# A change to a kernel

A Trainium2 kernel in raw Bass. Each change is traced through the code before it is run; then its result is given, and at the end why.

## The inputs

From the reference program:

~~~python
D_MODEL = 1024
BATCH = 1
SEQ = 256
DEPTH = 1
D_FF = 2816
PLE_DIM = 256
HG_HEADS = 4
HG_KDIM = 128
HG_VDIM = 128
HG_FDIM = HG_HEADS * HG_KDIM
HG_WIDTH = HG_HEADS * HG_VDIM
CHUNK = 64
MLA_HEADS = 4
Q_LORA = 256
KV_LORA = 128
NOPE_DIM = 128
ROPE_DIM = 64
V_DIM = 128
QK_DIM = NOPE_DIM + ROPE_DIM
MLA_WIDTH = MLA_HEADS * V_DIM
QBLOCK = 128
ROPE_THETA = 10000.0
MIX_WIDTH = HG_WIDTH + MLA_WIDTH
IN_SIZES = (HG_FDIM, HG_FDIM, HG_WIDTH, HG_WIDTH, Q_LORA, KV_LORA, ROPE_DIM)
IN_WIDTH = sum(IN_SIZES)
EPS = 1e-6
POOL_GROUPS = 4
POOL_WINDOWS = (2, 4, 8, 16)
POOL_GROUP_W = 128
POOL_W = POOL_GROUPS * POOL_GROUP_W
POOL_OUT_GROUP_W = D_MODEL // POOL_GROUPS
ATTN_HEADS = 16
HEAD_DIM = 64
ATTN_W = ATTN_HEADS * HEAD_DIM
Q_BLOCK = 128
N_BRANCH = 2
IN_W = POOL_W + 3 * ATTN_W + ATTN_HEADS + N_BRANCH * D_MODEL
PEER_HEADS = 8
N_KEYS = 128
N_EXPERTS = N_KEYS * N_KEYS
PEER_HALF = 128
PEER_KEY_DIM = 2 * PEER_HALF
PEER_TOPK = 16
TOK_CHUNK = 128
N_MOD = 6
def setup_inputs(seed=0):
    out = dict(first_inputs(seed))
    for name, value in second_inputs(seed + 1).items():
        if name != "x":
            out[name + "_2"] = value
    return out
def setup_inputs(seed=0):
    import zlib
    import numpy as np
    out = dict(_drawn_inputs(seed))
    spreads = {}
    factors = {'ln_ffn1': 4.16,
     'ln_mix': 2.889,
     'hg_out_norm': 4.942,
     'q_a_norm': 8.0,
     'kv_a_norm': 7.815,
     'ln_ffn2': 5.098,
     'ln_ple': 64.0,
     'norm1_g_2': 4.739,
     'pool_scale_2': 6.008,
     'norm2_g_2': 31.832,
     'final_g_2': 7.905}
    for name, (base, spread) in spreads.items():
        noise = np.random.default_rng([zlib.crc32(name.encode()), seed]).standard_normal(out[name].shape)
        drawn = base * np.exp(spread * noise) if base else spread * noise
        out[name] = __import__('jax').numpy.asarray(drawn.astype(out[name].dtype))
    for name, factor in factors.items():
        out[name] = (out[name] * factor).astype(out[name].dtype)
    return out
~~~

## The kernel

This version passes the check below. Parts that the changes do not touch are left out, as marked.

~~~python
from contextlib import ExitStack
import numpy as np
import concourse.bass as bass
from concourse import mybir
P = 128
T = 256
TB = T // P
D = 1024
C = D // P
FF = 2816
FC = FF // P
FB = FF // T
HH = 4
ROPE = 64
QK = 128 + ROPE
AH = 16
AD = 64
PH = 8
NK = 128
TK = 16
EPS = 1e-6
# ... lines 22 to 27 stand in the diff
RV = 8
UB = 4
UNITS = PH * TB
ARENA = 20400
AHEAD = 2
F32 = mybir.dt.float32
I32 = mybir.dt.int32
U32 = mybir.dt.uint32
ALU = mybir.AluOpType
# ... lines 37 to 44 stand in the diff
S_FFN2 = S_OUT + 4
S_DOWN2 = S_FFN2 + 2 * FB
S_PLE = S_DOWN2 + C
S_IN2 = S_PLE + 4
N_IN2 = 22
# ... lines 50 to 52 left out
def columns(widths):
    at, out = 0, {}
    for name, width in widths:
        out[name] = (at, at + width)
        at += width
    return out, at
VEC, N_VEC = columns([("ffn1", C), ("mix", C), ("ffn2", C), ("ple", C), ("final1", C), ("norm1", C),
                      ("norm2", C), ("pool_scale", C), ("hg_norm", HH), ("q_a", 2), ("kv_a", 1),
                      ("lb", 2 * HH), ("c", C), ("b_mod", 6 * C), ("b_f", 1)])
CON, N_CON = columns([("ident", P), ("swap", ROPE), ("causal", 2 * P), ("iota", TK), ("inv_freq", 1),
                      ("is_value", 1), ("not_value", 1), ("sel_q", AH), ("sel_k", AH)])
SMALL, N_SMALL = columns([("w_q_up", 2 * HH * QK), ("w_kv_up", HH * 2 * P), ("w_ple", 2 * D),
                          ("w_pool", 4 * T)])
class Chain:
    def __init__(self, eng, sem, apart):
        self.eng, self.sem, self.waited, self.n, self.turn = eng, sem, apart, 0, 0
# ... lines 69 to 74 left out
    def apart(self):
        self.eng.sem_inc(self.waited, 1)
    def loop(self, i, per):
        self.turn, self.start, self.per = i * per, self.n, per
    def end(self, turns):
        assert self.n - self.start == self.per, (self.n - self.start, self.per)
        self.n, self.turn = self.start + turns * self.per, 0
def program(nc, a, out):
    with ExitStack() as ctx:
        sems = {}
        def S(name):
            if name not in sems:
                sems[name] = ctx.enter_context(nc.semaphore(name))
            return sems[name]
        def sb(name, shape, dt=F32):
            return ctx.enter_context(nc.sbuf_tensor(name, shape, dt))
        ps = ctx.enter_context(nc.psum_tensor("ps", [P, 8, 512], F32))
        ring = sb("ring", [P, RING, SLOT22])
        vec = sb("vec", [P, N_VEC])
        con = sb("con", [P, N_CON])
        small = sb("small", [P, N_SMALL])
# ... lines 96 to 100 left out
        nrm = sb("nrm", [P, C, T])
        sq = sb("sq", [P, C, T])
        ones = sb("ones", [P, P])
# ... lines 104 to 108 left out
        mod = sb("mod", [P, 6 * C])
# ... lines 110 to 117 left out
        def carve(widths):
            at, views = 0, {}
            for name, width in widths:
                views[name] = arena[:, at:at + width]
                at += width
            assert at <= ARENA, at
            return views
        def heads(ap, n):
            return ap.rearrange("p (h t) -> p h t", h=n)
        def V(name, j=0, n=1):
            lo = VEC[name][0] + j
            return vec[:, lo:lo + n]
        def K(name, rows=P):
            lo, hi = CON[name]
            return con[0:rows, lo:hi]
        ident = K("ident")
        w_q_up = small[:, slice(*SMALL["w_q_up"])].rearrange("p (k n) -> p k n", k=2)
# ... lines 135 to 141 stand in the diff
                   ("qn", 1024), ("kn", 1024), ("va", 1024), ("pr", 1536), ("prT", 1536),
                   ("st", 64)])
        hq, hk, hqf = heads(m["q"], HH), heads(m["k"], HH), heads(m["qf"], HH)
        scT = m["sc"].rearrange("p (h b t) -> p h b t", h=HH, b=TB)
        sc7 = heads(m["sc7"], HH)
        hv = m["v"].rearrange("p (b n) -> p b n", b=TB)
        hg, ho = heads(m["g"], HH), heads(m["o"], HH)
        csq, osq, ostd = sq[:, 0:3, :], sq[:, 0:HH, :], sq[:, HH:C, :]
        cq, cqn = heads(m["cq"], 3), heads(m["cqn"], 3)
        xr, rot, rt = (heads(x, HH + 1) for x in (m["xr"], m["rot"], m["prT"][:, 0:(HH + 1) * T]))
        qn, kn = heads(m["qn"], HH), heads(m["kn"], HH)
        va = m["va"].rearrange("p (b n) -> p b n", b=TB)
        mixed = nrm
        s = carve([("qp", AH * T), ("kp", AH * T), ("v", TB * D), ("ga", C * T), ("gb", C * T),
                   ("pool", 4 * T), ("pr", 1536), ("prT", 1536), ("st", 64), ("f", 6 * T)])
        qp, kp = heads(s["qp"], AH), heads(s["kp"], AH)
        v2 = s["v"].rearrange("p (b n) -> p b n", b=TB)
        ga, gb, o2 = heads(s["ga"], C), heads(s["gb"], C), sq
        at = 0
        for name, groups in (("up", 4), ("s1", 4), ("s2", 3), ("s4", 2), ("s8", 1)):
            s[name] = small[:, at:at + groups * 272]
            at += groups * 272
        up, s1, s2, s4, s8 = (s[x].rearrange("p (g t) -> p g t", t=272) for x in ("up", "s1", "s2", "s4", "s8"))
        pooled = heads(s["pool"], 4)
        fl = heads(s["f"], 6)
        e = carve([("qT", 4 * T), ("U", RU * D), ("V", RV * D), ("junk", D), ("wk", 3 * 256), ("oh", 2 * 256), ("vals", UB * 64), ("sel", 32),
                   ("few", UB * 96)])
        qT = heads(e["qT"], 4)
        h2 = sq[:, :, :].rearrange("p c t -> p (c t)").rearrange("p (b n) -> p b n", b=TB)
        gtrow, fgrow = small[:, PH * 512:PH * 512 + D], lev_mask[:, :, :].rearrange("p l t -> p (l t)").bitcast(F32)
        gtb = inv_count[:, :, :].rearrange("p g t -> p (g t)").rearrange("p (c t) -> p c t", c=C)
        ubuf, vbuf = heads(e["U"], RU), heads(e["V"], RV)
        diag = nrm[:, :, :].rearrange("p c t -> p (c t)").rearrange("p (k t) -> p k t", k=TK)
        scores = small[:, 0:PH * 512].rearrange("p (h b n) -> p h b n", h=PH, b=TB)
        def pair(r):
            return ps[:, r, :].rearrange("p (t n) -> p t n", t=2)
        def slot8(r):
            return ring[:, r, 0:SLOT8].rearrange("p (k n) -> p k n", k=C)
        def slot22(r):
            return ring[:, r, :].rearrange("p (k n) -> p k n", k=FC)
        block = ctx.enter_context(nc.Block())
        @block.sync
        def _(sp):
            def load(src, at, slot, turn=0, free=True):
                r = slot % RING
# ... lines 187 to 194 stand in the diff
                    for j in range(RING):
                        load(src, i * RING + (at + j), slot + j, i * RING)
                for j in range(turns * RING, n):
# ... lines 198 to 206 stand in the diff
            stream(a["w22"], C, S_DOWN2, C)
            stream(a["w8"], at, S_PLE, S_END - S_PLE)
            for b in range(TB):
                sp.wait_ge(S("out_ready"), b + 1)
                sp.dma_start(out[b * P:(b + 1) * P, :], ubuf[:, b, :]).then_inc(S("stored"), 16)
            sp.wait_ge(S("stored"), 16 * TB)
        @block.tensor
        def _(pe):
            mm = nc.tensor.matmul
            def begin(slot, turn=0):
                pe.wait_ge(S(f"landed{slot % RING}"), turn * 4 + 16 * (slot // RING + 1))
                if slot >= RING:
                    pe.wait_ge(S("banks_freed"), turn + (slot - RING + 1))
            def features(slot, x, turn=0, n_at=None, tiles=((0, P), (P, P))):
                r = slot % RING
                begin(slot, turn)
                for t, (lo, width) in enumerate(tiles):
                    for k in range(C):
                        if n_at is not None and t == 0:
                            pe.wait_ge(S("normed"), n_at + k + 1)
                        last = mm(pair(r)[0:width, t, :], slot8(r)[:, k, lo:lo + width], x[:, k, :],
                                  start=(k == 0), stop=(k == C - 1))
                last.then_inc(S("slots_done"), 1)
            def tokens(slot, x):
                r = slot % RING
                begin(slot)
                for b in range(TB):
                    for k in range(C):
# ... lines 235 to 248 stand in the diff
                    pe.wait_ge(S("std_ready"), m)
                last = mm(ps[:, 4, 0:T], ones[:, :], sq[:, c, :], start=(c == 0), stop=(c == C - 1))
                if c == C - 1:
                    last.then_inc(S("sum_ready"), 1)
            def down(slot, m):
                for j in range(C):
                    r = (slot + j) % RING
                    begin(slot + j)
                    if j == 0:
                        pe.wait_ge(S("banks_freed"), slot)
                    for k in range(FC):
                        last = mm(ps[:, r, 0:T], slot22(r)[:, k, :], gu[:, k, :],
                                  start=(k == 0), stop=(k == FC - 1))
                    last.then_inc(S("slots_done"), 1)
                    if j >= 2:
                        square_sum(m, j - 2)
                square_sum(m, C - 2)
                square_sum(m, C - 1)
            def residual(slot, x, m, extra=None):
                for j in range(4):
                    features(slot + j, x)
                    if extra:
# ... lines 271 to 285 left out
            def values(n, value, probs):
# ... lines 287 to 289 left out
                for b in range(TB):
                    for hd in range(4):
                        at = 512 + hd * T + b * P
                        last = nc.tensor.transpose(ps[:, 6 + b, hd * P:(hd + 1) * P], probs[:, at:at + P], ident)
# ... lines 294 to 296 left out
                    pe.wait_ge(S("attended_read"), n)
                for hd in range(4):
                    last = value(hd)
                last.then_inc(S("attended"), 1)
            pe.wait_ge(S("constants"), 2)
# ... lines 302 to 318 stand in the diff
                    pe.wait_ge(S("std_ready"), 2)
                else:
                    pe.wait_ge(S("level_read"), n)
                for hd in range(HH):
                    for b in range(TB):
                        at = slice(b * P, (b + 1) * P)
                        last = mm(ps[:, 4 + hd // 2, (hd % 2 * 2 + b) * P:(hd % 2 * 2 + b + 1) * P],
                                  k[:, hd, at], q[:, hd, at], start=True, stop=True)
# ... lines 327 to 331 left out
            def latent_sums():
                pe.wait_ge(S("latent_squared"), 2)
                to = latent(0)
                mm(to[:, 0, :], ones[:, :], csq[:, 0, :], start=True, stop=False)
                mm(to[:, 0, :], ones[:, :], csq[:, 1, :], start=False, stop=True)
                mm(to[:, 1, :], ones[:, :], csq[:, 2, :], start=True, stop=True).then_inc(S("latent_ready"), 1)
            def q_up(n):
                to = latent(n)
# ... lines 340 to 342 left out
                for j in range(2):
                    hd = (n - 1) % 2 * 2 + j
                    for k in range(2):
                        last = mm(to[0:width, j, :], w_q_up[:, k, hd * QK + off:hd * QK + off + width],
                                  cqn[:, k, :], start=(k == 0), stop=(k == 1))
                last.then_inc(S("latent_ready"), 1)
            def k_up(n):
                to = latent(n)
                if n == 5:
                    pe.wait_ge(S("latent_normed"), 2)
                for j in range(2):
                    last = mm(to[:, j, :], w_kv_up[:, (n - 5) * 2 + j, 0:P], cqn[:, 2, :], start=True, stop=True)
                last.then_inc(S("latent_ready"), 1)
            def v_up(n):
                to = latent(n)
                b = n - 7
                mm(to.rearrange("p t n -> p (t n)"), cqn[:, 2, b * P:(b + 1) * P], w_kv_up[:, :, P:2 * P],
                   start=True, stop=True).then_inc(S("latent_ready"), 1)
            def swapped(n):
                to = latent(n)
# ... lines 363 to 368 left out
                mm(to.rearrange("p t n -> p (t n)")[0:ROPE, 0:width], K("swap", ROPE),
                   xr[0:ROPE, j:j + width // T, :], start=True, stop=True).then_inc(S("latent_ready"), 1)
            features(S_IN, nrm, n_at=C)
            features(S_IN + 1, nrm)
            features(S_IN + 2, nrm)
            features(S_IN + 3, nrm)
# ... lines 375 to 405 left out
            for hd in range(HH):
                to = ps[:, 6 + hd // 2, (hd % 2) * T:(hd % 2 + 1) * T]
# ... lines 408 to 418 left out
            def mla_score(hd, b, to):
                at, upto = slice(b * P, (b + 1) * P), (b + 1) * P
                mm(to, qn[:, hd, at], kn[:, hd, 0:upto], start=True, stop=False)
                return mm(to, rot[0:ROPE, hd, at], rot[0:ROPE, HH, 0:upto], start=False, stop=True)
            def mla_value(hd):
                to = ps[:, 5 + hd // 2, (hd % 2) * T:(hd % 2 + 1) * T]
# ... lines 425 to 435 left out
            turns = (2 * FB) // RING
# ... lines 437 to 469 left out
            def fa_value(group):
                def value(hd):
                    head = 4 * group + hd
                    rows = slice((hd % 2) * AD, (hd % 2 + 1) * AD)
                    to = ps[rows, 4, (hd // 2) * T:(hd // 2 + 1) * T]
# ... lines 475 to 481 left out
            pe.wait_ge(S("banks_freed"), S_IN2 + 12)
# ... lines 483 to 544 left out
            def weigh(j, k, turn):
                acc = 4 + 2 * (j % TB)
                g = j * TK + k
                pe.wait_ge(S("diagonals"), turn * TK + (g + 1))
                pe.wait_ge(S(f"v_landed{g % RV}"), turn * (TK * 16 // RV) + 16 * (g // RV + 1))
# ... lines 550 to 553 left out
            pe.wait_ge(S("banks_freed"), S_END)
# ... lines 555 to 559 left out
            with pe.Fori(0, UNITS // UB) as i:
                for j in range(UB):
                    for k in range(TK):
                        weigh(j, k, i * UB)
        @block.scalar
        def _(act):
# ... lines 566 to 568 left out
            act.dma_start(vec[:, :], a["vec"]).then_inc(S("vec_landed"), 16)
            act.dma_start(con[:, :], a["con"]).then_inc(S("vec_landed"), 16)
# ... lines 571 to 573 left out
            act.dma_start(small[:, :], a["small"]).then_inc(S("small_landed"), 16)
# ... lines 575 to 580 left out
            def square(m, c):
# ... lines 582 to 585 left out
                elif m in (1, 3):
                    act.wait_ge(S("banks_freed"), {1: S_DOWN1, 3: S_DOWN2}[m] + c + 1)
                else:
                    act.wait_ge(S("banks_freed"), {2: S_OUT, 4: S_PLE, 6: S_OUT2}[m] + c // 2 + 1)
# ... lines 590 to 592 left out
            def root(m):
                act.wait_ge(S("sum_ready"), m + 1)
                fn(std[:, 0, :], ps[:, 4, 0:T], ACT.Sqrt, bias=eps[:, 0:1], scale=1.0 / D).then_inc(S("std_ready"), 1)
            def shift(m, first):
                for c in range(C):
                    act.wait_ge(S("scaled"), (m - 5) * C + c + 1)
                    fn(nrm[:, c, :], nrm[:, c, :], ACT.Identity, bias=mod[:, first + c:first + c + 1]
# ... lines 600 to 606 left out
            own(fn(sin[:, :], ang[:, 0, :], ACT.Sin))
            fn(cos[:, :], ang[:, 0, :], ACT.Sin, scale=0.5).then_inc(S("sines"), 1)
            root(0)
            def gate(slot, width, turn=0, first=False):
                act.wait_ge(S("slots_done"), turn + (slot + 1))
# ... lines 612 to 620 stand in the diff
            def copied(slot, *ins):
                ins[-1].then_inc(S("banks_freed"), 1)
            act.wait_ge(S("banks_freed"), S_IN)
            for j in range(2):
                act.wait_ge(S("slots_done"), S_IN + j + 1)
                fn(heads(m["b1"], HH)[:, 2 * j:2 * j + 2, :], pair((S_IN + j) % RING), ACT.Sigmoid)
                copied(S_IN + j, fn(hk[:, 2 * j:2 * j + 2, :], pair((S_IN + j) % RING), ACT.Sigmoid, scale=-1.0))
            for j in range(2):
                act.wait_ge(S("slots_done"), S_IN + j + 3)
                copied(S_IN + 2 + j, fn(hq[:, 2 * j:2 * j + 2, :], pair((S_IN + 2 + j) % RING), ACT.Copy))
            act.wait_ge(S("slots_done"), S_IN + 5)
            copied(S_IN + 4, fn(cq[:, 0:2, :], pair((S_IN + 4) % RING), ACT.Copy))
            act.wait_ge(S("banks_freed"), S_IN + 5)
            fn(csq[:, 0:2, :], cq[:, 0:2, :], ACT.Square).then_inc(S("latent_squared"), 1)
            act.wait_ge(S("slots_done"), S_IN + 6)
# ... lines 636 to 638 left out
            def values_out(j):
                act.wait_ge(S("slots_done"), S_IN + 7 + j)
                copied(S_IN + 6 + j, fn(hv[:, :, j * T:(j + 1) * T], pair((S_IN + 6 + j) % RING), ACT.Copy))
            def latent_out(n, to, rows=P):
                act.wait_ge(S("latent_ready"), n + 1)
                src = ps[0:rows, 6 + n % 2, :]
                fn(to, src if len(to.shape) == 2 else src.rearrange("p (t n) -> p t n", t=2), ACT.Copy
# ... lines 646 to 655 left out
            def out_gate(j):
                act.wait_ge(S("slots_done"), S_IN + 9 + j)
# ... lines 658 to 690 left out
            for j in range(4):
                act.wait_ge(S("slots_done"), S_PLE + j + 1)
                if j:
                    act.wait_ge(S("banks_freed"), S_PLE + j)
# ... lines 695 to 709 left out
            act.wait_ge(S("banks_freed"), S_IN2)
            for dst, base in ((qp, S_IN2), (kp, S_IN2 + 4)):
                for j in range(4):
                    act.wait_ge(S("slots_done"), base + j + 1)
                    src = pair((base + j) % RING)
                    fn(dst[0:AD, 4 * j:4 * j + 4:2, :], src[0:AD, :, :], ACT.Copy)
                    copied(base + j, fn(dst[AD:P, 4 * j + 1:4 * j + 4:2, :], src[AD:P, :, :], ACT.Copy))
            for j in range(4):
                act.wait_ge(S("slots_done"), S_IN2 + 8 + j + 1)
                copied(S_IN2 + 8 + j, fn(v2[:, :, j * T:(j + 1) * T], pair((S_IN2 + 8 + j) % RING), ACT.Copy))
            def in2_out(j):
                slot = S_IN2 + 12 + j
                act.wait_ge(S("slots_done"), slot + 1)
                if j < 2:
                    copied(slot, fn(up[:, 2 * j:2 * j + 2, 16:16 + T], pair(slot % RING), ACT.Copy))
                else:
                    to = ga if j < 6 else gb
                    c = (j - 2) % 4 * 2
                    copied(slot, fn(to[:, c:c + 2, :], pair(slot % RING), ACT.Sigmoid))
# ... lines 729 to 742 left out
            def turned_out(to):
                nonlocal turned
                act.wait_ge(S("turned"), turned + 1)
                fn(to, ps[:, 5 + turned % 2, :], ACT.Copy).then_inc(S("turned_copied"), 1)
                turned += 1
            for hd in range(PH):
                r = (S_PQ + hd) % RING
                act.wait_ge(S("slots_done"), S_PQ + hd + 1)
                if hd == 0:
                    act.wait_ge(S("banks_freed"), S_PQ)
# ... lines 753 to 761 left out
                fn(scores[:, hd, :, :].rearrange("p b n -> p (b n)"), ps[:, r, :], ACT.Copy
                   ).then_inc(S("banks_freed"), 1)
# ... lines 764 to 772 left out
                   ).then_inc(S("gates_exp"), 1)
            def activate(j, turn=0):
                w = weights(j)
                act.wait_ge(S("dotted"), turn * TK + (j + 1) * TK)
                fn(w["act"], w["dots"], ACT.Gelu).then_inc(S("gelu_ready"), 1)
                act.wait_ge(S("weights"), turn + (j + 1))
                for k in range(TK):
                    g = j * TK + k
                    if isinstance(turn, int) and turn == 0 and g < TK:
                        pass
                    else:
                        act.wait_ge(S("weighed"), turn * TK + (g - TK + 1))
                    fn(diag[:, k, :], ident, ACT.Copy, scale=w["w"][:, k:k + 1]).then_inc(S("diagonals"), 1)
            for j in range(AHEAD):
                gate_exp(j)
            def expert_turn(turn, last):
                for j in range(UB):
                    activate(j, turn)
                    if not last or j + AHEAD < UB:
                        gate_exp(j + AHEAD, turn)
            expert_turn(0, False)
            with act.Fori(1, UNITS // UB - 1) as i:
                expert_turn(i * UB, False)
            expert_turn(UNITS - UB, True)
            for b in range(TB):
                act.wait_ge(S("summed"), b + 1)
                own(fn(ubuf[:, 2 + b, :], ubuf[:, b, :], ACT.Square, accum_out=lb[:, 4 + b, 0:1]))
                fn(lb[:, 6 + b, 0:1], lb[:, 4 + b, 0:1], ACT.Sqrt, bias=eps[:, 0:1], scale=1.0 / D
                   ).then_inc(S("last_std"), 1)
        @block.vector
        def _(dve):
# ... lines 804 to 812 left out
            def norm(m, gain, to, sem):
                inverse_std(m)
                for c in range(C):
                    v.scalar_tensor_tensor(to[:, c, :], h[:, c, :], gain[:, c:c + 1], rstd[:, 0, :], ALU.mult,
                                           ALU.mult).then_inc(S(sem), 1)
            dve.wait_ge(S("vec_landed"), 32)
            rows = V("lb", 0, 2 * HH).rearrange("p (r h) -> p r h", r=2)
# ... lines 820 to 825 left out
            own(v.tensor_scalar(ang[:, 2, :], ang[:, 1, :], ROUND, None, ALU.add))
            own(v.tensor_scalar(ang[:, 1, :], ang[:, 2, :], ROUND, None, ALU.subtract))
            for part in TURN:
                own(v.scalar_tensor_tensor(ang[:, 0, :], ang[:, 1, :], -part, ang[:, 0, :], ALU.mult, ALU.add))
            v.tensor_scalar(ang[:, 0, :], ang[:, 0, :], HALF_TURN, -HALF_TURN, ALU.min, ALU.max).then_inc(S("angle"), 1)
            norm(0, V("ffn1", 0, C), nrm, "normed")
            dve.wait_ge(S("sines"), 1)
            own(v.tensor_tensor(ang[:, 2, :], cos[:, :], cos[:, :], ALU.mult))
            own(v.tensor_scalar(cos[:, :], ang[:, 2, :], -2.0, 1.0, ALU.mult, ALU.add))
            dve.wait_ge(S("lb_exp"), 1)
            own(v.tensor_tensor(lb[:, 4, :], lb[:, 2, :], lb[:, 3, :], ALU.add))
            own(v.reciprocal(lb[:, 5, :], lb[:, 4, :]))
            own(v.tensor_tensor(lb[:, 0, :], lb[:, 2, :], lb[:, 5, :], ALU.mult))
            own(v.tensor_scalar(lb[:, 1, :], lb[:, 0, :], -1.0, 1.0, ALU.mult, ALU.add))
            def gated(slot, b, silus, turn=0):
                dve.wait_ge(S("slots_done"), turn + (slot + 2))
# ... lines 842 to 865 stand in the diff
                    v.scalar_tensor_tensor(h[:, j, :], ps[:, (slot + j) % RING, 0:T], 0.5, h[:, j, :], ALU.mult,
# ... lines 867 to 872 stand in the diff
                if hd % 2 == 0:
                    dve.wait_ge(S("banks_freed"), S_IN + hd // 2 + 1)
                one_less, low = lb[:, 1, hd:hd + 1], lb[:, 0, hd:hd + 1]
                v.tensor_scalar(f[:, hd, :], raw[:, hd, :], one_less, low, ALU.mult, ALU.add)
                own(v.tensor_scalar(hk[:, hd, :], hk[:, hd, :], one_less, None, ALU.mult))
            dve.wait_ge(S("banks_freed"), S_IN + 4)
# ... lines 879 to 887 left out
            def widen(n):
                z = 2 ** n
                src, dst = m[f"b{n % 2}"], m[f"b{(n + 1) % 2}"]
                blocks = HH * T // z
                whole = src[:, 0:blocks].rearrange("p (n two) -> p n two", two=2)
# ... lines 893 to 897 left out
                dve.sem_inc(S("level_operands"), 1)
# ... lines 899 to 901 left out
            def latent_inverse():
                dve.wait_ge(S("latent_copied"), 1)
                own(v.reciprocal(rstd[:, :, :].rearrange("p a t -> p (a t)"), std[:, :, :].rearrange("p a t -> p (a t)")))
                for k in range(2):
                    last = v.scalar_tensor_tensor(cqn[:, k, :], cq[:, k, :], V("q_a", k), rstd[:, 0, :], ALU.mult, ALU.mult)
                last.then_inc(S("latent_normed"), 1)
                v.scalar_tensor_tensor(cqn[:, 2, :], cq[:, 2, :], V("kv_a"), rstd[:, 1, :], ALU.mult, ALU.mult
                                       ).then_inc(S("latent_normed"), 1)
            latent_inverse()
            for n in range(2, LEVELS + 1):
# ... lines 912 to 916 left out
                if n >= 5:
# ... lines 918 to 923 left out
                    dve.sem_inc(S("rotated"), 1)
            dve.wait_ge(S("level_ready"), LEVELS + 2)
            v.tensor_copy(m["sc7"], ps[:, 4, :]).then_inc(S("scores_built"), 1)
            v.tensor_tensor(rot[0:ROPE, :, :], rot[0:ROPE, :, :], rt[0:ROPE, :, :], ALU.add).then_inc(S("rope_done"), 1)
            dve.wait_ge(S("hg_out"), 1)
            own(v.tensor_copy(m["o"], ps[:, 6:8, :].rearrange("p b n -> p (b n)")))
            dve.sem_inc(S("hg_copied"), 1)
# ... lines 931 to 936 left out
            def softmax(n, pr, st, scale):
# ... lines 938 to 950 left out
                dve.sem_inc(S("logits"), 1)
            def normalise(n, pr, st):
# ... lines 953 to 960 left out
                dve.sem_inc(S("probs_ready"), 1)
# ... lines 962 to 966 left out
            dve.wait_ge(S("banks_freed"), S_OUT)
            for j in range(4):
                dve.wait_ge(S("slots_done"), S_OUT + j + 1)
                v.tensor_tensor(h[:, 2 * j:2 * j + 2, :], pair((S_OUT + j) % RING), h[:, 2 * j:2 * j + 2, :], ALU.add
                                ).then_inc(S("banks_freed"), 1)
# ... lines 972 to 978 left out
            for j in range(4):
# ... lines 980 to 983 left out
                v.tensor_tensor(h[:, 2 * j:2 * j + 2, :], silu[:, :, :], h[:, 2 * j:2 * j + 2, :], ALU.add
                                ).then_inc(S("banks_freed"), 1)
                dve.sem_inc(S("ple_added"), 1)
# ... lines 987 to 1007 left out
            for row, odd in ((AD, 0), (0, 1)):
                rs = slice(row, row + 32)
                for dst, src, sel in ((qp, 0, "sel_q"), (kp, 1, "sel_k")):
                    v.tensor_tensor(dst[rs, odd:AH:2, :], over(fl[rs, src, :], AH // 2),
                                    cols(con[rs, CON[sel][0] + odd:CON[sel][1]:2], T), ALU.add
# ... lines 1013 to 1020 left out
            dve.wait_ge(S("banks_freed"), S_OUT2)
            for c in range(C):
# ... lines 1023 to 1025 left out
                ins = v.scalar_tensor_tensor(ga[:, c, :], ps[:, 5 + g % 2, t * T:(t + 1) * T], V("pool_scale", c),
# ... lines 1027 to 1032 left out
            v.tensor_tensor(gb[:, :, :], gb[:, :, :], ga[:, :, :], ALU.add).then_inc(S("branches"), 1)
            for j in range(4):
                dve.wait_ge(S("slots_done"), S_OUT2 + j + 1)
                for t in range(2):
                    c = 2 * j + t
                    ins = v.scalar_tensor_tensor(h[:, c, :], pair((S_OUT2 + j) % RING)[:, t, :],
                                                 mod[:, 2 * C + c:2 * C + c + 1], h[:, c, :], ALU.mult, ALU.add)
                ins.then_inc(S("banks_freed"), 1)
            modulated_norm(6, V("norm2", 0, C), 4 * C)
            v.tensor_tensor(gtb, cols(mod[:, 5 * C:6 * C], P),
                            ones[:, :].unsqueeze(1).to_broadcast([P, C, P]), ALU.mult).then_inc(S("gate_columns"), 1)
# ... lines 1044 to 1050 left out
            def choose(j, head, turn=0):
# ... lines 1052 to 1055 left out
                dve.wait_ge(S("banks_freed"), head + (S_PQ + 1))
                src = scores[:, head, b, :] if isinstance(head, int) else \
                    scores[:, bass.ds(head, 1), b, :].rearrange("p a n -> p (a n)")
                own(v.tensor_copy(work[:, 0:256], src), apart=True)
                for p in range(2):
                    top16(work[:, p * NK:(p + 1) * NK], vals[:, p * 16:(p + 1) * 16], index[:, p * 16:(p + 1) * 16],
                          work[:, 256:256 + NK])
                own(v.tensor_copy(work[:, 512:544], index))
                cand = work[:, 0:256]
                own(v.tensor_tensor(cand.rearrange("p (i j) -> p i j", i=TK), cols(vals[:, 0:TK], TK),
                                    over(vals[:, TK:2 * TK], TK), ALU.add), apart=True)
                top16(cand, vals[:, 32:48], index[:, 0:16], work[:, 256:512])
                if j >= AHEAD or not isinstance(turn, int):
                    pass
                own(v.tensor_scalar(few[:, 17:18], vals[:, 32:33], -1.0, None, ALU.mult))
                dve.sem_inc(S("chosen"), 1)
                own(v.tensor_scalar(index[:, 16:32], index[:, 0:16], TK - 1, None, ALU.bitwise_and))
                own(v.tensor_scalar(index[:, 0:16], index[:, 0:16], 4, None, ALU.logical_shift_right))
                own(v.tensor_copy(work[:, 544:576], index))
                hot = e["oh"].rearrange("p (k j) -> p k j", j=TK)
                own(v.tensor_tensor(hot, cols(work[:, 544:576], TK), over(iota, 2 * TK), ALU.is_equal))
                hot4 = e["oh"].rearrange("p (s k j) -> p s k j", s=2, j=TK)
                lists = work[:, 512:544].rearrange("p (s j) -> p s j", s=2).unsqueeze(2).to_broadcast([P, 2, TK, TK])
                own(v.tensor_tensor(hot4, hot4, lists, ALU.mult))
                own(v.tensor_reduce(work[:, 576:608], hot, AX, ALU.add))
                if j >= UB or not isinstance(turn, int):
                    dve.wait_ge(S("weighed"), turn * TK + (j - UB + 1) * TK)
                v.scalar_tensor_tensor(few[:, 80:96].bitcast(U32), work[:, 576:592], float(NK), work[:, 592:608],
                                       ALU.mult, ALU.add).then_inc(S("indices"), 1)
            def dots(j, turn=0):
                b = j % TB
                few = e["few"][:, j * 96:(j + 1) * 96]
                for k in range(TK):
                    g = j * TK + k
                    dve.wait_ge(S(f"u_landed{g % RU}"), turn * (TK * 16 // RU) + 16 * (g // RU + 1))
                    own(v.tensor_tensor_reduce(out=e["junk"], in0=ubuf[:, g % RU, :], in1=h2[:, b, :], scale=1.0,
                                               scalar=0.0, op0=ALU.mult, op1=ALU.add, accum_out=few[:, 32 + k:33 + k]))
                    dve.sem_inc(S("dotted"), 1)
# ... lines 1094 to 1101 left out
            for j in range(AHEAD):
                choose(j, j // TB)
            def expert_turn(i, last):
                turn = i * UB
                for j in range(UB):
                    dots(j, turn)
                    weigh(j, turn)
                    if not last or j + AHEAD < UB:
                        choose(j + AHEAD, i * (UB // TB) + (j + AHEAD) // TB, turn)
            turns = UNITS // UB
# ... lines 1112 to 1114 left out
            with dve.Fori(1, turns - 1) as i:
                own.loop(i - 1, per_turn)
                expert_turn(i, False)
            own.end(turns - 2)
            expert_turn(turns - 1, True)
# ... lines 1120 to 1122 left out
            for b in range(TB):
                dve.wait_ge(S("weighed"), UNITS * TK - (TB - 1 - b) * TK)
                own(v.tensor_tensor(e["junk"], ps[:, 4 + 2 * b:6 + 2 * b, :].rearrange("p a n -> p (a n)"), gtrow, ALU.mult))
                v.tensor_tensor(ubuf[:, b, :], e["junk"], ps[:, 2 * b:2 * b + 2, :].rearrange("p a n -> p (a n)"), ALU.add).then_inc(S("summed"), 1)
# ... lines 1127 to 1129 left out
                                       ).then_inc(S("out_ready"), 1)
        @block.gpsimd
        def _(pool):
            g = nc.gpsimd
            own = Chain(pool, S("pool_own"), S("pool_waited"))
# ... lines 1135 to 1140 stand in the diff
            pool.wait_ge(S("ple_ready"), 4)
            for name in ("up", "s1", "s2", "s4", "s8"):
                g.memset(s[name], 0.0)
            g.memset(s["qp"], 0.0)
            own(g.memset(s["kp"], 0.0))
            pool.sem_inc(S("padded"), 1)
            pool.wait_ge(S("small_landed"), 16 * 5)
            pool.wait_ge(S("banks_freed"), S_IN2 + 14)
            t0 = 16
            for dst, src, first, lag in ((s1, up, 0, 1), (s2, s1, 1, 2), (s4, s2, 1, 4), (s8, s4, 1, 8)):
                n = dst.shape[1]
                own(g.tensor_tensor(dst[:, :, t0:t0 + T], src[:, first:first + n, t0:t0 + T],
                                    src[:, first:first + n, t0 - lag:t0 - lag + T], ALU.add))
            for k, src in enumerate((s1, s2, s4, s8)):
                own(g.tensor_tensor(pooled[:, k, :], src[:, 0, t0:t0 + T], inv_count[:, k, :], ALU.mult))
            g.tensor_tensor(pooled[:, :, :], pooled[:, :, :], up[:, :, t0:t0 + T], ALU.subtract).then_inc(S("pooled"), 1)
            def fetch(j, turn, table, to, ring_size, landed, used):
# ... lines 1158 to 1160 left out
                for k in range(TK):
                    row = j * TK + k
                    if not (isinstance(turn, int) and turn * TK + row < ring_size):
                        pool.wait_ge(S(used), turn * TK + (row - ring_size + 1))
                        own.apart()
                    g.indirect_dma_start(to[:, row % ring_size, :], None, table,
                                         bass.IndirectOffsetOnAxis(ap=few[:, 80 + k:81 + k].bitcast(U32), axis=0)
                                         ).then_inc(S(f"{landed}{row % ring_size}"), 16)
# ... lines 1169 to 1179 left out
            with pool.Fori(1, UNITS // UB - 1) as i:
# ... lines 1181 to 1183 left out
TURN_INV = float(1.0 / (2.0 * np.pi))
HALF_TURN = 3.1415925
ROUND = float(1.5 * 2 ** 23)
def constants():
    con = np.zeros((P, N_CON), np.float32)
    def put(name, value, rows=P):
        con[:rows, CON[name][0]:CON[name][1]] = value
    put("ident", np.eye(P))
    swap = np.zeros((ROPE, ROPE))
# ... lines 1193 to 1197 left out
    tri = np.where(np.arange(P)[:, None] >= np.arange(P)[None, :], 0.0, NEG)
    put("causal", np.concatenate([np.zeros((P, P)), tri], 1))
    put("iota", np.arange(TK)[None, :])
    inv = (10000.0 ** (-np.arange(half, dtype=np.float64) / half)).astype(np.float32)
    put("inv_freq", np.concatenate([inv, inv])[:, None], ROPE)
    rows = np.arange(P) % 64
    put("is_value", (rows < AH)[:, None].astype(np.float32))
    put("not_value", ((rows >= AH) & (rows < 2 * AH))[:, None].astype(np.float32))
    put("sel_q", (rows[:, None] == AH + np.arange(AH)[None, :]).astype(np.float32))
    put("sel_k", (rows[:, None] == np.arange(AH)[None, :]).astype(np.float32))
    at = np.arange(P)
    masks = np.zeros((P, LEVELS + 1, P), np.int32)
    masks[:, 0] = np.eye(P)
    for n in range(LEVELS):
        sb, tb = at[:, None] >> n, at[None, :] >> n
        masks[:, n + 1] = (sb % 2 == 0) & (tb == sb + 1)
    inv_count = np.stack([1.0 / np.minimum(np.arange(T) + 1, 2 ** (g + 1)) for g in range(4)]).astype(np.float32)
    return con, masks, inv_count.reshape(1, 4 * T)
def kernel(**inputs):
    import concourse.bacc as bacc
    from concourse.bass_utils import run_bass_kernel_spmd
    x = {k: np.asarray(v) for k, v in inputs.items()}
    def slots(w, width=T):
        k, n = w.shape[0] // P, w.shape[1] // width
        return w.reshape(k, P, n, width).transpose(2, 1, 0, 3).reshape(n, P, k * width)
    def by_feature(w):
        return w.reshape(-1, P).T
    w_in, w_in2 = x["w_in"][0], x["w_in_2"][0]
    gate1, up1, mod = (slots(x[n][0]) for n in ("w1_gate", "w1_up", "w_mod_2"))
# ... lines 1227 to 1234 stand in the diff
    for b in range(FB):
        w8 += [gate2[b], up2[b]]
    w8 += list(slots(x["w_ple_gate"][0]))
    w8 += list(slots(np.concatenate([w_in2[:, 512:3584], w_in2[:, 0:512], w_in2[:, 3600:5648]], 1)))
    w8 += list(slots(x["w_out_2"][0]))
    w8 += list(slots(x["peer_w_query_2"][0]))
    w22 = np.concatenate([slots(x["w1_down"][0], P), slots(x["w2_down"][0], P)])
    con, masks, inv_count = constants()
    f_cols = w_in2[:, 3584:3600]
    wf = np.zeros((D, 96), np.float32)
    b_f = np.zeros((P, 1), np.float32)
    for at in (0, 16, 64, 80):
        wf[:, at:at + AH] = f_cols
        b_f[at:at + AH, 0] = x["b_f_2"][0]
    table = {"ffn1": "ln_ffn1", "mix": "ln_mix", "ffn2": "ln_ffn2", "ple": "ln_ple", "final1": "ln_final",
             "norm1": "norm1_g_2", "norm2": "norm2_g_2", "pool_scale": "pool_scale_2", "hg_norm": "hg_out_norm",
             "q_a": "q_a_norm", "kv_a": "kv_a_norm", "lb": "hg_lb_logits", "c": "c_2", "b_mod": "b_mod_2"}
    vec = np.concatenate([b_f if n == "b_f" else by_feature(x[table[n]]) for n in VEC], 1)
    small = np.concatenate([slots(x["w_q_up"][0], HH * QK)[0], x["w_kv_up"][0], slots(x["w_ple_proj"][0], D)[0],
                            x["w_pool_2"][0].transpose(1, 0, 2).reshape(P, 4 * T)], 1)
    arrays = {
        "x": slots(x["x"][0].T)[0].reshape(P, C, T),
# ... lines 1257 to 1263 stand in the diff
        "final_g": x["final_g_2"].reshape(1, D),
    }
    nc = bacc.Bacc("TRN2", target_bir_lowering=False, num_devices=1)
    feeds, aps = {}, {}
    for name, value in arrays.items():
        value = np.ascontiguousarray(value)
        feeds[f"in_{name}"] = value
        aps[name] = nc.dram_tensor(f"in_{name}", value.shape, mybir.dt.from_np(value.dtype), kind="ExternalInput").ap()
    out = nc.dram_tensor("out", (T, D), F32, kind="ExternalOutput").ap()
    program(nc, aps, out)
    result = run_bass_kernel_spmd(nc, [feeds], core_ids=[0])
    return result.results[0]["out"].reshape(1, T, D)
~~~

## The check

Each version is built for the chip and then run in the instruction-level simulator with its race detector on. The run must end, and the outputs must be finite and agree with the reference within bounds. A version can fail by a data race, a semaphore race, a deadlock, NaN or inf, wrong values, a read of memory that it has not written, or a refusal by the build. The simulator fills memory that was never written with NaN and refuses most reads of bytes that still belong to an earlier tile. The race detector takes semaphore waits and drains, with what follows from them, as order. Queue order serves between TensorE's matmuls and transposes, except in the row-tile case below; on another engine it does not order a compute instruction's write after an earlier compute instruction's read, whatever the distance. It also counts as data races, when nothing orders them, two engines on one PSUM bank and 32-partition quadrant, reads included; two matmuls from different row tiles of one tiling mode into one bank and quadrant; and two Pool instructions in which different Q7 cores both read or both write the same 16 partitions, the cores being counted from each operand's start partition. A wait on an engine's compute instruction covers its earlier compute instructions. Most reads of SBUF or PSUM bytes last written under another tensor's name are refused, padding included.

## Change 1, to the kernel above

~~~diff
--- before.py
+++ after.py
@@ -22,6 +22,8 @@
 SLOT8 = C * T
 SLOT22 = FC * P
 RING = 4
+MODS = 6 * D // T
+MOD_RING = 2
 NEG = -3.0e38
 LEVELS = 7
 RU = 8
@@ -37,8 +39,7 @@
 ACT = mybir.ActivationFunctionType
 AX = mybir.AxisListType.X
 S_FFN1 = 0
-S_MOD = S_FFN1 + 4 * FB
-S_DOWN1 = S_MOD + 2
+S_DOWN1 = S_FFN1 + 2 * FB
 S_IN = S_DOWN1 + C
 N_IN = 10
 S_OUT = S_IN + N_IN
@@ -135,7 +136,10 @@
         w_kv_up = small[:, slice(*SMALL["w_kv_up"])].rearrange("p (h n) -> p h n", h=HH)
         w_ple = small[:, slice(*SMALL["w_ple"])].rearrange("p (k n) -> p k n", k=2)
         w_pool = small[:, slice(*SMALL["w_pool"])].rearrange("p (g n) -> p g n", g=4)
-        gu = heads(carve([("gu", FC * T)])["gu"], FC)
+        ff = carve([("gu", FC * T), ("wm", MOD_RING * SLOT8), ("sum", MODS * T)])
+        gu = heads(ff["gu"], FC)
+        wm = ff["wm"].rearrange("p (r k n) -> p r k n", r=MOD_RING, k=C)
+        mod_sum = heads(ff["sum"], MODS)
         m = carve([("q", 1024), ("k", 1024), ("qf", 1024), ("sc", 1024), ("sc7", 512), ("b0", 1024),
                    ("b1", 1024), ("v", 1024), ("g", 1024), ("o", 1024), ("cq", 768), ("cqn", 768), ("xr", 1280),
                    ("rot", 1280),
@@ -187,8 +191,15 @@
                 if free:
                     sp.wait_ge(S("slots_done"), turn + (slot - RING + 1))
                 words = src.shape[2]
-                sp.dma_start(ring[:, r, 0:words], src[at, :, :] if isinstance(at, int) else
-                             src[bass.ds(at, 1), :, :].rearrange("a p n -> p (a n)")).then_inc(S(f"landed{r}"), 16)
+                sp.dma_start(ring[:, r, 0:words], row(src, at)).then_inc(S(f"landed{r}"), 16)
+            def row(src, at):
+                return src[at, :, :] if isinstance(at, int) else src[bass.ds(at, 1), :, :].rearrange("a p n -> p (a n)")
+            def load_mod(j, turn=0, free=True):
+                r = j % MOD_RING
+                if free:
+                    sp.wait_ge(S("mod_summed"), turn + (j - MOD_RING + 1))
+                sp.dma_start(wm[:, r, :, :].rearrange("p k n -> p (k n)"), row(a["wmod"], turn + j)
+                             ).then_inc(S(f"mod_landed{r}"), 16)
             def stream(src, at, slot, n):
                 turns = n // RING
                 with sp.Fori(0, turns) as i:
@@ -198,9 +209,24 @@
                     load(src, at + j, slot + j)
             for j in range(RING):
                 load(a["w8"], j, j, free=False)
-            stream(a["w8"], RING, RING, S_DOWN1 - RING)
+            for j in range(MOD_RING):
+                load_mod(j, free=False)
+            turns = (2 * FB - RING) // RING
+            with sp.Fori(0, turns) as i:
+                for j in range(RING):
+                    load(a["w8"], i * RING + (RING + j), RING + j, i * RING)
+                    load_mod(MOD_RING + j, i * RING)
+            mods = MOD_RING + turns * RING
+            for j in range((turns + 1) * RING, 2 * FB):
+                load(a["w8"], j, j)
+                load_mod(mods)
+                mods += 1
+            for j in range(C):
+                load(a["w22"], j, S_DOWN1 + j)
+                if mods < MODS:
+                    load_mod(mods)
+                    mods += 1
             at = S_DOWN1
-            stream(a["w22"], 0, S_DOWN1, C)
             n = S_DOWN2 - S_IN
             stream(a["w8"], at, S_IN, n)
             at += n
@@ -235,14 +261,12 @@
                         last = mm(pair(r)[:, b, :], x[:, k, b * P:(b + 1) * P], slot8(r)[:, k, :],
                                   start=(k == 0), stop=(k == C - 1))
                 last.then_inc(S("slots_done"), 1)
-            def modulation(slot, turn=0):
-                r = slot % RING
-                begin(slot, turn)
-                for t in range(2):
-                    for k in range(C):
-                        last = mm(ps[:, r, t:t + 1], slot8(r)[:, k, t * P:(t + 1) * P], V("c", k),
-                                  start=(k == 0), stop=(k == C - 1))
-                last.then_inc(S("slots_done"), 1)
+            def modulation():
+                pe.wait_ge(S("mod_summed"), MODS)
+                for j in range(2 * MODS):
+                    last = mm(ps[:, 5, j:j + 1], mod_sum[:, j // 2, (j % 2) * P:(j % 2 + 1) * P], ones[:, 0:1],
+                              start=True, stop=True)
+                last.then_inc(S("mod_ready"), 1)
             def square_sum(m, c):
                 pe.wait_ge(S("squared"), m * C + c + 1)
                 if c == 0 and m:
@@ -302,17 +326,17 @@
             pe.wait_ge(S("vec_landed"), 32)
             for c in range(C):
                 square_sum(0, c)
-            def ffn1_block(slot, turn=0, n_at=None):
-                features(slot, nrm, turn, n_at)
-                features(slot + 1, nrm, turn)
-                modulation(slot + 2, turn)
-                modulation(slot + 3, turn)
-            ffn1_block(0, n_at=0)
-            with pe.Fori(0, FB - 1) as i:
-                ffn1_block(4, i * 4)
-            modulation(S_MOD)
-            modulation(S_MOD + 1)
+            features(S_FFN1, nrm, n_at=0)
+            for j in range(1, RING):
+                features(j, nrm)
+            turns = (2 * FB - RING) // RING
+            with pe.Fori(0, turns) as i:
+                for j in range(RING):
+                    features(RING + j, nrm, i * RING)
+            for j in range((turns + 1) * RING, 2 * FB):
+                features(j, nrm)
             down(S_DOWN1, 1)
+            modulation()
             def level(n, q, k):
                 pe.wait_ge(S("level_operands"), n + 1)
                 if n == 0:
@@ -612,9 +636,10 @@
                 if not first:
                     act.wait_ge(S("banks_freed"), turn + (slot - width + 2))
                 fn(silu[:, :, :], pair(slot % RING), ACT.Silu).then_inc(S("silu_ready"), 1)
-            gate(0, 4, first=True)
-            with act.Fori(0, FB - 1) as i:
-                gate(4, 4, i * 4)
+            gate(0, 2, first=True)
+            with act.Fori(0, FB // 2) as i:
+                gate(2, 2, i * 4)
+                gate(4, 2, i * 4)
             for c in range(C):
                 square(1, c)
             root(1)
@@ -842,24 +867,10 @@
                 dve.wait_ge(S("silu_ready"), silus)
                 v.tensor_tensor(gu[:, b, :] if isinstance(b, slice) else gu[:, bass.ds(b, 2), :], silu[:, :, :],
                                 pair((slot + 1) % RING), ALU.mult).then_inc(S("banks_freed"), 2)
-            def modulated(slot, col, turn=0):
-                dve.wait_ge(S("slots_done"), turn + (slot + 1))
-                lo = VEC["b_mod"][0]
-                if isinstance(col, int):
-                    v.tensor_tensor(mod[:, col:col + 2], ps[:, slot % RING, 0:2], vec[:, lo + col:lo + col + 2],
-                                    ALU.add).then_inc(S("banks_freed"), 1)
-                else:
-                    v.tensor_tensor(mod[:, bass.ds(col, 2)], ps[:, slot % RING, 0:2], vec[:, bass.ds(col + lo, 2)],
-                                    ALU.add).then_inc(S("banks_freed"), 1)
             gated(0, slice(0, 2), 1)
-            modulated(2, 0)
-            modulated(3, 2)
-            with dve.Fori(0, FB - 1) as i:
-                gated(4, i * 2 + 2, i + 2, i * 4)
-                modulated(6, i * 4 + 4, i * 4)
-                modulated(7, i * 4 + 6, i * 4)
-            modulated(S_MOD, 4 * FB)
-            modulated(S_MOD + 1, 4 * FB + 2)
+            with dve.Fori(0, FB // 2) as i:
+                gated(2, i * 4 + 2, i * 2 + 2, i * 4)
+                gated(4, i * 4 + 4, i * 2 + 3, i * 4)
             def half_residual(slot):
                 for j in range(C):
                     dve.wait_ge(S("slots_done"), slot + j + 1)
@@ -867,6 +878,8 @@
                                            ALU.add).then_inc(S("banks_freed"), 1)
             half_residual(S_DOWN1)
             norm(1, V("mix", 0, C), nrm, "normed")
+            dve.wait_ge(S("mod_ready"), 1)
+            own(v.tensor_tensor(mod[:, :], ps[:, 5, 0:2 * MODS], V("b_mod", 0, 2 * MODS), ALU.add))
             f = heads(m["b0"], HH)
             raw = heads(m["b1"], HH)
             for hd in range(HH):
@@ -1135,6 +1148,18 @@
             g.memset(eps[:, :], EPS)
             g.memset(zeros[:, :], 0.0)
             g.memset(ones[:, :], 1.0).then_inc(S("constants"), 2)
+            pool.wait_ge(S("vec_landed"), 32)
+            turns = MODS // MOD_RING
+            with pool.Fori(0, turns) as i:
+                own.loop(i, MOD_RING * C)
+                for r in range(MOD_RING):
+                    to = mod_sum[:, bass.ds(i * MOD_RING + r, 1), :].rearrange("p a n -> p (a n)")
+                    pool.wait_ge(S(f"mod_landed{r}"), i * 16 + 16)
+                    own(g.tensor_scalar(to, wm[:, r, 0, :], V("c", 0), None, ALU.mult))
+                    for k in range(1, C):
+                        own(g.scalar_tensor_tensor(to, wm[:, r, k, :], V("c", k), to, ALU.mult, ALU.add))
+                    pool.sem_inc(S("mod_summed"), 1)
+            own.end(turns)
             pool.wait_ge(S("slots_done"), S_IN)
             g.memset(m["sc"], 0.0).then_inc(S("scores_zeroed"), 1)
             pool.wait_ge(S("slots_done"), S_PLE)
@@ -1227,8 +1252,7 @@
     gate2, up2 = slots(x["w2_gate"][0]), slots(x["w2_up"][0])
     w8 = []
     for b in range(FB):
-        w8 += [gate1[b], up1[b], mod[2 * b], mod[2 * b + 1]]
-    w8 += [mod[2 * FB], mod[2 * FB + 1]]
+        w8 += [gate1[b], up1[b]]
     latent = np.concatenate([w_in[:, 2048:2496], np.zeros((D, 64), np.float32)], 1)
     w8 += list(slots(np.concatenate([w_in[:, 512:1024], w_in[:, 0:512], latent, w_in[:, 1024:2048]], 1)))
     w8 += list(slots(x["w_out"][0]))
@@ -1257,7 +1281,7 @@
         "p": slots(x["p"][0, 0].T)[0].reshape(P, 2, T),
         "pos": x["positions"].reshape(1, T).astype(np.int32),
         "vec": vec, "con": con, "lev_mask": masks, "inv_count": inv_count,
-        "w8": np.stack(w8), "w22": w22, "small": small,
+        "w8": np.stack(w8), "wmod": mod, "w22": w22, "small": small,
         "wf": slots(wf, 96)[0].reshape(P, C, 96),
         "keys": x["peer_sub_keys_2"][0].reshape(2 * PH, NK, P).transpose(2, 0, 1),
         "expert_u": x["peer_u_2"][0], "expert_v": x["peer_v_2"][0],
~~~

### Trace

1. Hunks in order.
 - Constants `MODS = 6*1024/256 = 24`, `MOD_RING = 2`.
 - `S_MOD` goes and `S_DOWN1` becomes 22.
 - The arena carve `ff` adds `wm` and `mod_sum` behind `gu`.
 - SP gains `row` and `load_mod` (semaphores `mod_landed0/1`, `mod_summed`), and the FFN1 and down loads are rewritten.
 - PE `modulation` becomes 48 one-column matmuls into bank 5, with `mod_ready`. The FFN1 loop runs over 22 slots.
 - ACT and DVE loops run `FB // 2` turns of two gates.
 - DVE reads bank 5 into `mod` after `norm(1)`.
 - Pool multiplies and accumulates `wm` into `mod_sum`.
 - Host: `w8` loses the mod slots and `wmod` is added.

2. Slot numbers. FB = 11, so `S_DOWN1` = 22 and `S_IN` = 30. They were 46 and 54. The shift is 24, a multiple of RING, so every later slot keeps its bank. Host `w8` now holds 22 blocks before the `S_IN` blocks, and SP restarts with `at = S_DOWN1` = 22. The indices agree.

3. Arena. `gu` takes 22*256 = 5632 columns (0 to 5632), `wm` 2*2048 = 4096 (to 9728), `sum` 24*256 = 6144 (to 15872). This is below 20400, and the arena tensor itself does not grow.

4. SP trips.
 - First: slots 0 to 3, then mod blocks 0 and 1 without a wait.
 - `turns = 18//4 = 4`. Turn i, j loads w8 row 4i+4+j after `slots_done >= 4i+j+1`, and mod row 4i+2+j after `mod_summed >= 4i+j+1`, into `wm` half j%2.
 - Last loop trip, i=3, j=3: w8 row 19, mod row 17.
 - Then w8 20 and 21 with mods 18 and 19, then w22 rows 0 to 3 with mods 20 to 23. Total 24 = MODS. w22 rows 4 to 7 go alone.
 - In `load_mod`, `row(a["wmod"], turn + j)` gets an int outside the loop and an expression inside it, which `row` separates.

5. Could two DMAs share `mod_landed{r}` in flight? Block j+2 is issued only after `mod_summed >= j+1`, which Pool raises after waiting for block j to land. One DMA is in flight per semaphore, so the full-count warning of the Trainium skill's DMA page is met: `i * 16 + 16` is the full count of transfer i+1 on that half.

6. PE FFN1. `features(RING + j, nrm, i*RING)` waits landed 16i+32 and `banks_freed >= 4i+j+1`. Trip i=0, j=0: landed0 >= 32, freed >= 1. Trip i=3, j=3: slot 19, landed3 >= 80, freed >= 16. Slots 20 and 21 wait landed 96 and freed 17 and 18. All 22 slots run, and `down` waits `banks_freed >= 22`.

7. ACT. `gate(2, 2, 4i)` waits `slots_done >= 4i+3` and `banks_freed >= 4i+2`; `gate(4, 2, 4i)` waits 4i+5 and 4i+4. At i=4 the slots are 18 and 20, making 11 gates in all. Could `silu` be overwritten while DVE reads it? DVE frees by 2 on the multiply that reads it, and 4i+2 counts all earlier gated blocks. Closed by the `banks_freed` wait. Banks 2 and 0 match slots 2+4i and 4+4i.

8. DVE. `gated(2, i*4+2, i*2+2, i*4)` uses silu count 2i+2, and the second call 2i+3, which is 11 at i=4. It writes `gu` 20 and 21, exactly FC = 22. The up banks are 3 and 1. `banks_freed` ends at 22, from DVE alone, so the removed single increments leave no missing count.

9. Pool count. One body makes, per r, 1 + 7 `own` calls: 8*2 = 16 = `MOD_RING * C`, so `own.end` passes its assertion, and n goes to 12*16 = 192. The body of `Chain.__call__` is left out; with `loop` and `end` the targets are turn + n. Turn i writes `mod_sum` 2i and 2i+1, the last being 23.

10. Pool hazards. The in-place accumulate reads `to` after the preceding write, and each is wrapped in `own`. The Trainium skill's GPSIMD page warns that Q7 cores are not ordered between instructions; every operand here starts at partition 0, so a core meets only its own partitions. `pool.sem_inc(S("mod_summed"), 1)` is a sequencer increment, which alone signals no completion; it follows the `own` on the last accumulate, whose job elsewhere in the code is that same wait. `vec` is read after `vec_landed >= 32`, both DMAs.

11. Are the Pool operands legal? All are SBUF fp32, [128,256], with a [P,1] scalar from `vec`; no PSUM. Whether the build takes `scalar_tensor_tensor` with a pointer scalar on Pool is not stated by the Trainium skill. No printed line of the passing kernel uses that form on Pool. This stays a residual risk.

12. Arithmetic. `mod_sum[p, j, n]` = sum over k of w[128k+p, 256j+n]*c[128k+p]. The matmul with `ones[:, 0:1]` sums partitions: lhsT is [128,128], rhs [128,1], out column j = block j//2, half j%2, which is feature 128j+m. `b_mod` by feature has the same layout, 48 columns = `2 * MODS`. Values match the old formula up to rounding order.

13. PSUM bank 5. Each of the 48 matmuls has `start=True`. The clear covers the whole bank's bits but not data, and nothing accumulates, so earlier columns survive. `mod_ready` rides on the last matmul. DVE reads bank 5 after it, with `own`. The next visible writer is `level(0)` through `4 + hd // 2`, behind `level_operands >= 1`; the visible increment of that semaphore is DVE's and comes after the `own` read. The line for its first increment lies among left-out ones. ACT reads only bank 4 in this stretch, and the latent banks are 6 and 7.

14. Deadlock? PE waits `mod_summed >= 24` after `down`. Block 23 is issued after w22 row 3, whose wait is `slots_done >= 22`, met by FFN1 alone. Pool waits only on landings and `vec_landed`. DVE's `norm(1)` needs `std_ready`, from sums inside `down`, before `modulation`; its `mod_ready` wait then needs PE and Pool only. No cycle. `features(S_IN, n_at=C)` waits on `normed`, produced before DVE's wait.

15. Reuse of the arena. `b1` (5632 to 6656), `v`, `g` and `o` lie on `wm`; `cq`, `cqn`, `xr`, `rot`, `qn`, `kn` lie on `mod_sum`. ACT first writes `b1` after `slots_done >= S_IN + 1`. That PE increment comes after the `mod_summed` wait and after the modulation matmuls, which TensorE completes in order. So both Pool's reads and PE's reads precede. `cq` comes later still. Pool's `sc` memset (3072 to 4096) waits `slots_done >= 30`, after all reads of `gu`.

16. Delayed `mod` write. The readers printed (`shift`, DVE's residual and `gtb`) are in the second half; DVE's own follow in its queue behind an `own` wait, and ACT's follow DVE's `scaled`. Bytes are written before the first read.

17. Weighing. No failing line appears. The riskiest access is the reuse of `wm` and `mod_sum` by the mixer buffers, closed by `pe.wait_ge(S("mod_summed"), MODS)` ahead of the `S_IN` slots. The remaining doubt is the build's acceptance of the Pool instruction form, then bank 5 ahead of `level(0)`. The forecast is a pass.

Verdict before the run: it passes the check (chance of passing: 79 in 100).

### Result

The version was refused by the build.

~~~text
ValueError: I-6700: Engine Pool is invalid for TensorScalarPtr instruction. Must be DVE. A scalar_tensor_tensor runs only on the Vector engine (DVE), and the compiler refuses the program. Use nc.vector.scalar_tensor_tensor
  line 1297, in kernel: program(nc, aps, out)
  line 1144, in program: @block.gpsimd
  line 1160, in _: own(g.scalar_tensor_tensor(to, wm[:, r, k, :], V("c", k), to, ALU.mult, ALU.add))
~~~

## Trying a fix

Step 11 left this open. Line 1160, the Pool `g.scalar_tensor_tensor` over `wm`, `V("c", k)` and `to`, is the form refused with I-6700 as DVE-only. The same multiply and add must be split into Pool forms, with the `own` count following.

~~~diff
--- before.py
+++ after.py
@@ -1152,5 +1152,5 @@
             turns = MODS // MOD_RING
             with pool.Fori(0, turns) as i:
-                own.loop(i, MOD_RING * C)
+                own.loop(i, MOD_RING * (2 * C - 1))
                 for r in range(MOD_RING):
                     to = mod_sum[:, bass.ds(i * MOD_RING + r, 1), :].rearrange("p a n -> p (a n)")
@@ -1158,5 +1158,6 @@
                     own(g.tensor_scalar(to, wm[:, r, 0, :], V("c", 0), None, ALU.mult))
                     for k in range(1, C):
-                        own(g.scalar_tensor_tensor(to, wm[:, r, k, :], V("c", k), to, ALU.mult, ALU.add))
+                        own(g.tensor_scalar(wm[:, r, k, :], wm[:, r, k, :], V("c", k), None, ALU.mult))
+                        own(g.tensor_tensor(to, to, wm[:, r, k, :], ALU.add))
                     pool.sem_inc(S("mod_summed"), 1)
             own.end(turns)
~~~

Pool scales each `wm` slice from k = 1 on in place and adds it to `to`; the build call before line 1160 already took `tensor_scalar`, and `pooled` uses `tensor_tensor`. One body makes 2 * (1 + 14) = 30 `own` calls, matching `MOD_RING * (2 * C - 1)`, so 360 in all. The reload of `wm` still waits for `mod_summed`. The risk is a later refusal of the pointer scalar, or a fault that the build error hid. Chance of passing: 82 in 100.

The patched version passed the check.

The run confirms that the build takes `tensor_scalar` with a pointer scalar on Pool, and that the split form ends, agrees with the reference and raises no race; it was not run on a chip. That the add reads `wm` only after the in-place scaling rests on the wait in `own`, whose call body is among the left-out lines. The patch cures the fault for the check and keeps the change whole. It gives up the single multiply-add and the unscaled contents of `wm`. DVE, whose block prints `v.scalar_tensor_tensor`, is another place to mend.

## Why change 1 failed

The deciding rule is the message's own: a `scalar_tensor_tensor` runs only on the Vector engine, and the compiler refuses it on Pool. It is a rule about the instruction form on an engine, so legal shapes, memory and dtype do not help. Before the change these lines did not exist: the printed Pool block held `memset`, `tensor_tensor` and indirect DMA, and the modulation product was done by TensorE.

On a chip. The build refuses this version, so no program exists and nothing reaches a chip.

The trace in hindsight. Step 11 left the deciding question open. It asked "Are the Pool operands legal?", settled memory, dtype and shape, and then left the instruction form on Pool as "a residual risk". Step 17 went wrong: it said that no failing line appears, though the Pool `scalar_tensor_tensor` line is refused, and it turned that open question into a pass at 79. Step 13 is also wrong in a detail that does not decide the case: ACT does not read only bank 4 there, since its copies and sigmoids from `S_IN` on read banks 0 to 3 through `pair((S_IN + j) % RING)`. None of these is bank 5.

The printed code gave a warning: `scalar_tensor_tensor` appears only through `v` in the DVE block. Usage alone does not prove the rule, and `tensor_scalar` was just as new on Pool, yet the patched version builds with it. Still, a form without support in the printed code deserved much more weight.

The recounted numbers hold for the failing version: 24 blocks, 22 slots, 16 chain steps per Pool turn, and 15872 of 20400 arena columns. The steps on ordering and deadlock describe a program that was never built. The patched version keeps that schedule apart from 30 chain steps per Pool turn, and it passed; neither a deadlock nor a fault in bank 5 ahead of `level(0)`, step 17's second doubt, appeared there.

To carry over. When a change moves arithmetic to another engine, check each instruction form against that engine as well as its operands. In particular, a `scalar_tensor_tensor` placed on Pool is refused by the build, since it runs only on DVE.
